# A change to a kernel

A Trainium2 kernel in raw Bass. Each change is traced through the code before it is run; then its result is given, and at the end why.

## The inputs

From the reference program:

~~~python
D_MODEL = 1024
BATCH = 1
SEQ = 512
DEPTH = 2
N_MIXERS = 3
N_A = len(range(0, DEPTH, N_MIXERS))
N_B = len(range(1, DEPTH, N_MIXERS))
N_C = len(range(2, DEPTH, N_MIXERS))
N_SUBLAYERS = 3
N_MOD = 3
CONV_WIDTH = 31
N_HEADS = 16
HEAD_DIM = D_MODEL // N_HEADS
Q_BLOCK = 128
POOL_WINDOWS = (2, 4, 8, 16)
POOL_GROUPS = len(POOL_WINDOWS)
POOL_GROUP_DIM = D_MODEL // POOL_GROUPS
D_FF = ((8 * D_MODEL // 3 + 127) // 128) * 128
EPS = 1e-6
kernel_name = "hybrid_conv_stickbreak_pool_macaron"
_drawn_inputs = setup_inputs
def setup_inputs(seed: int = 0) -> dict:
    key = jax.random.key(seed)
    ks = jax.random.split(key, 26)
    n = lambda k, shape, s: jax.random.normal(k, shape, jnp.float32) * s
    D, F, G = D_MODEL, D_FF, POOL_GROUP_DIM
    return {
        "x": n(ks[0], (BATCH, SEQ, D), 1.0),
        "c": n(ks[1], (BATCH, D), 1.0),
        "cond_w": n(ks[2], (D, D), D ** -0.5),
        "cond_b": n(ks[3], (D,), 0.02),
        "ada_w": n(ks[4], (DEPTH, D, N_SUBLAYERS * N_MOD * D), 0.1 * D ** -0.5),
        "ada_b": n(ks[5], (DEPTH, N_SUBLAYERS * N_MOD * D), 0.02),
        "norm_g": 1.0 + n(ks[6], (DEPTH, N_SUBLAYERS, D), 0.02),
        "ffn_w1": n(ks[7], (DEPTH, 2, D, F), D ** -0.5),
        "ffn_w3": n(ks[8], (DEPTH, 2, D, F), D ** -0.5),
        "ffn_w2": n(ks[9], (DEPTH, 2, F, D), F ** -0.5),
        "a_w_in": n(ks[10], (N_A, D, 2 * D), D ** -0.5),
        "a_b_in": n(ks[11], (N_A, 2 * D), 0.02),
        "a_dw": n(ks[12], (N_A, CONV_WIDTH, D), CONV_WIDTH ** -0.5),
        "a_dw_b": n(ks[13], (N_A, D), 0.02),
        "a_ln_g": 1.0 + n(ks[14], (N_A, D), 0.02),
        "a_ln_b": n(ks[15], (N_A, D), 0.02),
        "a_w_out": n(ks[16], (N_A, D, D), D ** -0.5),
        "a_b_out": n(ks[17], (N_A, D), 0.02),
        "b_w_qkv": n(ks[18], (N_B, D, 3 * D), D ** -0.5),
        "b_q_g": 1.0 + n(ks[19], (N_B, HEAD_DIM), 0.02),
        "b_k_g": 1.0 + n(ks[20], (N_B, HEAD_DIM), 0.02),
        "b_w_o": n(ks[21], (N_B, D, D), D ** -0.5),
        "p_w": n(ks[22], (N_C, POOL_GROUPS, G, G), G ** -0.5),
        "p_b": n(ks[23], (N_C, POOL_GROUPS, G), 0.02),
        "p_scale": 1.0 + n(ks[24], (N_C, D), 0.1),
    }
def setup_inputs(seed=0):
    import zlib
    import numpy as np
    out = dict(_drawn_inputs(seed))
    spreads = {}
    factors = {'cond_b': 8.0,
     'a_b_in': 4.394,
     'a_ln_g': 4.194,
     'a_ln_b': 4.71,
     'a_b_out': 2.816,
     'b_q_g': 8.0,
     'b_k_g': 22.63}
    for name, (base, spread) in spreads.items():
        noise = np.random.default_rng([zlib.crc32(name.encode()), seed]).standard_normal(out[name].shape)
        drawn = base * np.exp(spread * noise) if base else spread * noise
        out[name] = __import__('jax').numpy.asarray(drawn.astype(out[name].dtype))
    for name, factor in factors.items():
        out[name] = (out[name] * factor).astype(out[name].dtype)
    return out
~~~

## The kernel

This version passes the check below. Parts that the changes do not touch are left out, as marked.

~~~python
from contextlib import ExitStack
import numpy as np
import concourse.bass as bass
from concourse import mybir
F32 = mybir.dt.float32
F32R = mybir.dt.float32r
ALU = mybir.AluOpType
ACT = mybir.ActivationFunctionType
P = 128
S = 512
D = 1024
F = 2816
KD = D // P
KF = F // P
HF = KF // 2
W = 31
PB = [5] * KD
TV = [W - 4 * b for b in PB]
PB_AT = [4 * sum(PB[:c]) for c in range(KD)]
PBM = max(PB)
PIVOT = 4
# ... lines 22 to 27 left out
SLAB = KD * 2 * P
DOWN = HF * P
GW = 512
# ... lines 31 to 33 left out
N_UP = [0, 50, 88, 142]
N_DOWN = [n + KF for n in N_UP]
N_CONV = N_DOWN[0] + 2 * KD
N_OUT = N_CONV + KD
N_QKV = N_DOWN[2] + 2 * KD
# ... lines 39 to 48 left out
STEP0 = sum(START_ROWS)
Q_FFN = [6, 20, 31]
# ... lines 51 to 56 stand in the diff
        def sb(name, shape, dt=F32):
            return ctx.enter_context(nc.sbuf_tensor(name, shape, dt))
        def sem(name):
            return ctx.enter_context(nc.semaphore(name))
        x = sb("x", [P, KD, S])
        h_hi = sb("h_hi", [P, KD, S], F32R)
        h_lo = sb("h_lo", [P, KD, S], F32R)
        act_tmp = sb("act_tmp", [P, 2, S])
        with nc.sbuf_tensor("sq_tmp", [P, 2, S], F32) as sq_tmp:
            pass
        parts = sb("parts", [P, 2, S], F32R)
        ss = sb("ss", [P, S])
# ... lines 69 to 72 left out
        ones = sb("ones", [P, P])
        ones_r = sb("ones_r", [P, P], F32R)
        st_r = sb("st_r", [P, 4], F32R)
        vec = sb("vec", [P, NVEC])
        mods = sb("mods", [P, 2 * 9 * KD])
        e_pre = sb("e_pre", [P, KD])
        e_col = sb("e_col", [P, KD])
# ... lines 80 to 85 stand in the diff
        w0 = sb("w0", [P, 2, SLAB], F32R)
        raw = [raw0, None]
        wsp = [w0, None]
        with ExitStack() as scope:
            def ov(name, shape, dt=F32):
                return scope.enter_context(nc.sbuf_tensor(name, shape, dt))
# ... lines 92 to 94 left out
            g_hi = ov("g_hi", [P, KF, S], F32R)
            g_lo = ov("g_lo", [P, KF, S], F32R)
# ... lines 97 to 99 left out
        with ExitStack() as scope:
# ... lines 101 to 105 left out
            prod = ov("prod", [P, KD, S])
# ... lines 107 to 111 left out
        with ExitStack() as scope:
# ... lines 113 to 117 left out
            a_hi = ov("a_hi", [P, QL], F32R)
            a_lo = ov("a_lo", [P, QL], F32R)
            a_f = ov("a_f", [P, QL])
            qk = ov("qk", [P, 2 * KD, S])
# ... lines 122 to 127 stand in the diff
            y = ov("y", [32, 4, S])
            y_hi = ov("y_hi", [32, S], F32R)
            y_lo = ov("y_lo", [32, S], F32R)
            sel_f = ov("sel_f", [32, KD, P])
            con_f = ov("con_f", [P, 4, P])
            ind = ov("ind", [P, KD, 32])
        ps = ctx.enter_context(nc.psum_tensor("ps", [P, 8, S], F32))
        pair = [[ps[:, 0, :], ps[:, 1, :]], [ps[:, 2, :], ps[:, 3, :]]]
        down_ps = [ps[:, 4, :], ps[:, 5, :]]
        row = ps[:, 6, :]
# ... lines 138 to 147 left out
        raw_s = [sem("raw0_in"), sem("raw1_in")]
# ... lines 149 to 154 left out
        lo_done = sem("lo_done")
        slab_done = sem("slab_done")
# ... lines 157 to 162 left out
        mod_done = sem("mod_done")
# ... lines 164 to 176 left out
        gs_done = sem("gs_done")
        gate_done = sem("gate_done")
        rdiag_done = sem("rdiag_done")
        row_done = sem("row_done")
# ... lines 181 to 186 stand in the diff
        g_full = sem("g_full")
        ghi_done = sem("ghi_done")
        g_done = sem("g_done")
        x_done = sem("x_done")
        sig_done = sem("sig_done")
        u_done = sem("u_done")
# ... lines 193 to 208 left out
        qk_done = sem("qk_done")
        qksq_done = sem("qksq_done")
# ... lines 211 to 234 left out
        def vcol(name, i, n=1):
            return vec[:, VEC[name] + i:VEC[name] + i + n]
        def mod(layer, sub, which, i=0, n=KD):
            at = ((layer * 3 + sub) * 3 + which) * KD + i
            return mods[:, at:at + n]
        def f32(ap):
            return ap.bitcast(F32)
# ... lines 242 to 246 left out
        def restack(queue, c, groups):
# ... lines 248 to 251 left out
            for g in groups:
                for j in range(4):
                    at = TV[c] + PB[c] * j
                    queue.dma_start(u_blk[32 * j:32 * j + 32, c % 2, g, 0:n],
                                    u[32 * g:32 * g + 32, c % 2, at:at + n]).then_inc(ublk_s[c % 2], 16)
        def h_parts(m):
            return 4 * m + (4 if m > 2 else 0)
        def h_odd_parts(m):
# ... lines 260 to 265 stand in the diff
        def _(sp):
            def load(n, src, cols=SLAB):
                if n >= 2:
                    sp.wait_ge(lo_done, n - 1)
                sp.dma_start(raw[n % 2][:, 0:cols], src).then_inc(raw_s[n % 2], 16)
# ... lines 271 to 279 left out
            def ffn_loads(j):
                nb = Q_BODIES[j]
# ... lines 282 to 437 left out
        def _(act):
# ... lines 439 to 443 left out
            def square(m, c, src, ready, value):
# ... lines 445 to 447 left out
                act.activation(sq_tmp[:, c % 2, :], src, ACT.Square).then_inc(sq_done, 1)
# ... lines 449 to 451 left out
            def root(m):
                if m == 2:
                    act.wait_ge(vec_step, 4 * m + 1)
                    act.activation(st[:, 4:8], st[:, 0:4], ACT.Sqrt).then_inc(sqrt_done, 1)
                    return
# ... lines 457 to 465 stand in the diff
                        act.wait_ge(hsum_done, h_odd_parts(m) + c // 2 + 1)
# ... lines 467 to 488 stand in the diff
                            up_step(j, i, s, ada=True)
                if nb < 10:
                    with act.Fori(nb + 1, 10) as i:
                        for s in range(2):
                            up_step(j, i, s)
                for s in range(2):
                    up_step(j, 10, s, split=False, ada=(nb == 11))
                    hi(N_DOWN[j] + s, DOWN)
                if not last:
                    table()
                for d in range(KD):
                    if d < KD - 1:
                        hi(N_DOWN[j] + 2 * d + 2, DOWN)
                        hi(N_DOWN[j] + 2 * d + 3, DOWN)
                    elif not last:
# ... lines 504 to 509 stand in the diff
            act.activation(st[:, 21:22], ones[:, 0:1], ACT.Silu)
            act.wait_ge(mod_done, 2)
            act.activation(e_col[:, :], e_pre[:, :], ACT.Silu).then_inc(e_done, 1)
# ... lines 513 to 519 left out
            ffn(0, 1, N_CONV)
            root(1)
            h_his(1, 0, 1)
            def distance(c):
# ... lines 524 to 532 stand in the diff
                    act.wait_ge(dw_s, 32)
                    act.wait_ge(pad_done, 3)
                if c >= 1:
                    act.wait_ge(vodd_done, c)
                act.wait_ge(u_done, c + 1)
                act.activation(v_odd[:, :], u[:, c % 2, 1:1 + S], ACT.Copy, scale=dw[:, c, 1:2]).then_inc(tap_one, 1)
# ... lines 539 to 545 left out
            for c in range(KD):
                act.wait_ge(t_done, KD * 2 + c + 1)
                act.activation(t_buf(c), t_buf(c), ACT.Silu, scale=vcol("ln_g", c),
                               bias=vcol("ln_b", c)).then_inc(yact_done, 1)
                act.wait_ge(yact_done, c + 1)
                act.activation(h_hi[:, c, :], t_buf(c), ACT.Copy).then_inc(hhi_done, 1)
            def out_steps(n0, m, nxt):
                for i in range(4):
                    if i < 2:
                        hi(n0 + i + 2)
                    elif i == 2:
# ... lines 557 to 562 stand in the diff
            root(3)
            h_his(3, 0, 2)
            ffn(1, 4, N_UP[2])
# ... lines 566 to 573 left out
            for s in range(12):
                if s < 11:
                    hi(N_QKV + s + 2)
                if s < 8:
                    for c in (2 * s, 2 * s + 1):
                        act.wait_ge(qk_done, c + 1)
                        if c >= 2:
                            act.wait_ge(ind_done, c - 1)
                        act.activation(sq_tmp[:, c % 2, :], qk[:, c, :], ACT.Square).then_inc(qksq_done, 1)
                else:
                    act.wait_ge(slab_done, N_QKV + s + 1)
# ... lines 585 to 632 left out
        def _(dve):
            def lo(n, cols=SLAB):
                dve.wait_ge(hi_done, n + 1)
                dve.tensor_tensor(wsp[n % 2][:, 1, 0:cols], raw[n % 2][:, 0:cols], f32(wsp[n % 2][:, 0, 0:cols]), ALU.subtract) \
                    .then_inc(lo_done, 1)
# ... lines 638 to 659 left out
            def factor(m):
# ... lines 661 to 682 left out
                for part in range(2):
                    if part == 1:
                        dve.tensor_tensor(y0, sd, f32(st_r[:, :]), ALU.subtract).then_inc(facr_step, 1)
                    dve.wait_ge(facr_step, 2 * m + part + 1)
                    dve.tensor_tensor(
                        (fac_hi, fac_lo)[part].rearrange("p (c m) -> p c m", c=4),
# ... lines 689 to 701 stand in the diff
                    for b in (c, c + 1):
                        if b >= 4 and b % 2:
                            dve.wait_ge(h_odd_done, h_odd_parts(m) + b // 2 - 1)
                        elif b >= 4:
                            dve.wait_ge(h_done, h_parts(m) + b // 2 - 1)
                        dve.scalar_tensor_tensor(out=t_buf(b), in0=x[:, b, :], scalar=gs[:, b:b + 1],
                                                 in1=row, op0=ALU.mult, op1=ALU.mult).then_inc(t_done, 1)
                    dve.wait_ge(hhi_done, KD * m + c + 1)
# ... lines 710 to 715 stand in the diff
                dve.wait_ge(gate_done, k)
# ... lines 717 to 729 stand in the diff
                    dve.tensor_tensor(wsp[s][:, 1, :], raw[s][:, :], f32(wsp[s][:, 0, :]), ALU.subtract) \
                        .then_inc(lo_done, 1)
                else:
                    lo(N_DOWN[j] + s, DOWN)
                if ada:
                    q = Q_FFN[j] + i
                    if s == 0 and take:
# ... lines 737 to 752 stand in the diff
                        ada_take(Q_FFN[j] + nb - 1)
# ... lines 754 to 764 stand in the diff
                        lo(N_DOWN[j] + 2 * d + 3, DOWN)
                    if j == 0 and 1 <= d <= 6:
                        q, s = Q_DOWN + (d - 1) // 2, (d - 1) % 2
                        if s == 0:
                            ada_take(q - 1)
                        dve.wait_ge(ada_s, 16 * (2 * q - 11 + s))
# ... lines 771 to 776 stand in the diff
            for q in range(6):
                if q == 2:
# ... lines 779 to 787 left out
                ada_half(q, 1, stage[(2 * q + 1) % 6], act_tmp[:, q % 2, :], rows=START_ROWS[q] - 4)
            lo(N_UP[0])
# ... lines 790 to 798 stand in the diff
            for b in range(2):
                last = dve.memset(u[:, b, 0:W - 1], 0.0)
                last.then_inc(pad_done, 1)
            dve.drain().then_inc(pad_done, 1)
# ... lines 803 to 806 left out
            def taps(c, lo_t, hi_t):
                for t in range(lo_t, hi_t):
                    src = u[:, c % 2, t:t + S]
                    w = dw[:, c, t:t + 1]
                    dst = v[:, c, :] if t % 2 == 0 else v_odd[:, :]
# ... lines 812 to 820 left out
            def combine(c):
                dve.wait_ge(tapp_done, c + 1)
                dve.wait_ge(vodd_done, c + 1)
                dve.tensor_tensor(v[:, c, :], v[:, c, :], down_ps[c % 2], ALU.add).then_inc(v_done, 1)
            def from_pivot(c):
                dve.wait_ge(pivot_done, 1)
# ... lines 827 to 839 stand in the diff
                    lo(N_CONV + c + 2)
                taps(c, 1, 5)
# ... lines 842 to 871 left out
            for c in range(KD + 1):
                if c < KD:
# ... lines 874 to 876 left out
                    dve.tensor_tensor(t_buf(c), v[:, c, :], row, ALU.mult).then_inc(t_done, 1)
                if c + 5 < KD:
                    centre(c + 5)
                if c >= 1:
                    b = c - 1
                    dve.wait_ge(hhi_done, KD * 2 + b + 1)
                    dve.tensor_tensor(h_lo[:, b, :], t_buf(b), f32(h_hi[:, b, :]), ALU.subtract) \
                        .then_inc(h_done, 1)
            gate(0, 1, 2, 1.0)
            dve.tensor_tensor(gb[:, :], gt[:, :], vcol("b_out", 0, KD), ALU.mult).then_inc(gb_done, 1)
# ... lines 887 to 897 stand in the diff
                        dve.wait_ge(half_done, i)
# ... lines 899 to 912 stand in the diff
            def head_factors(g):
                dve.wait_ge(ind_done, KD * (g + 1))
                dve.tensor_scalar(y[:, 0, :], ps[0:32, 6 + g, :], 1.0 / HD, EPS, ALU.mult, ALU.add).then_inc(yv_done, 1)
# ... lines 916 to 918 left out
                dve.tensor_tensor(y[:, 3, :], y[:, 2, :], y[:, 2, :], ALU.mult).then_inc(yn_step, 1)
                dve.wait_ge(yn_step, 4 * g + 2)
                dve.scalar_tensor_tensor(out=y[:, 3, :], in0=y[:, 3, :], scalar=-0.5, in1=y[:, 0, :], op0=ALU.mult,
                                         op1=ALU.mult).then_inc(yn_step, 1)
# ... lines 923 to 930 left out
                dve.tensor_tensor(y_lo[:, :], y[:, 3, :], f32(y_hi[:, :]), ALU.subtract).then_inc(y_done, 1)
            def normalise(b):
                dve.wait_ge(bc_done, b + 1)
                dve.scalar_tensor_tensor(out=qk[:, b, :], in0=qk[:, b, :], scalar=vcol("qk_g", b // KD),
                                         in1=spread_bank(b), op0=ALU.mult, op1=ALU.mult).then_inc(qkn_done, 1)
# ... lines 936 to 942 stand in the diff
                    for b in range(2):
                        dve.wait_ge(vhi_done, 2 * (s - 8) + b + 1)
                        at = (slice(None), slice(2 * b, 2 * b + 2), slice(256 * (s - 8), 256 * (s - 7)))
                        dve.tensor_tensor(v_lo[at], pair[s % 2][b].rearrange("p (c n) -> p c n", c=2),
                                          f32(v_hi[at]), ALU.subtract).then_inc(vlo_done, 1)
# ... lines 948 to 1007 left out
            o_low(HEADS - 2)
# ... lines 1009 to 1018 stand in the diff
                        dve.wait_ge(half_done, 3 + i)
# ... lines 1020 to 1027 stand in the diff
            def triple(dst, a_hi_, a_lo_, b_hi_, b_lo_, start, stop):
                pe.matmul(dst, a_hi_, b_hi_, start=start, stop=False, skip_group_check=True)
                pe.matmul(dst, a_hi_, b_lo_, start=False, stop=False, skip_group_check=True)
                return pe.matmul(dst, a_lo_, b_hi_, start=False, stop=stop, skip_group_check=True)
            def two_chunks(slot, banks, m=None, between=None, at_k=2):
                w = wsp[slot]
                for k in range(KD):
                    if k == at_k and between:
                        between()
                    at = [slice((2 * k + b) * P, (2 * k + b + 1) * P) for b in range(2)]
                    if m is None:
                        for b in range(2):
                            last = triple(banks[b], w[:, 0, at[b]], w[:, 1, at[b]], h_hi[:, k, :], h_lo[:, k, :],
                                          k == 0, k == KD - 1)
                        continue
                    pe.wait_ge(hhi_done, KD * m + k + 1)
                    for b in range(2):
                        for part in range(2):
                            pe.matmul(banks[b], w[:, part, at[b]], h_hi[:, k, :], start=(k == 0 and part == 0),
                                      stop=False, skip_group_check=True)
                    if m == 2 or k % 2 == 0:
                        pe.wait_ge(h_done, h_parts(m) + (k if m == 2 else k // 2) + 1)
                    else:
                        pe.wait_ge(h_odd_done, h_odd_parts(m) + k // 2 + 1)
                    for b in range(2):
# ... lines 1053 to 1058 stand in the diff
                    for k in range(KD):
                        at = slice((2 * k + b) * P, (2 * k + b + 1) * P)
                        last = triple(banks[b], w[:, 0, at], w[:, 1, at], h_hi[:, k, :], h_lo[:, k, :],
                                      k == 0, k == KD - 1)
                    last.then_inc((half_done, slab_done)[b], 1)
            def stats(m):
                sums(m)
                spread(m)
            def sums(m):
                def add(src, first, sem_):
                    for c in range(4):
                        last = pe.matmul(row[:, c:c + 1], src[:, c * P:(c + 1) * P], ones[:, 0:1],
                                         start=(first and c == 0), stop=not first, skip_group_check=True)
                    if sem_ is not None:
                        last.then_inc(sem_, 1)
                pe.wait_ge(ss_step, ss_steps(m) + 6)
                add(ss, True, None)
                pe.wait_ge(sq_done, KD * m + KD)
                add(sq_tmp[:, 1, :], False, stat_done)
            def spread(m):
                pe.wait_ge(rdiag_done, 2 * m + 1)
                pe.matmul(row, ones_r[:, :], fac_hi, start=True, stop=False)
                pe.wait_ge(rdiag_done, 2 * m + 2)
                pe.matmul(row, ones_r[:, :], fac_lo, start=False, stop=True).then_inc(row_done, 1)
# ... lines 1083 to 1087 left out
            def ada_reduce_split(n):
                pe.wait_ge(accl_done, n)
                for c in range(4):
                    at = slice(c * P, (c + 1) * P)
# ... lines 1092 to 1114 left out
            def up_step(j, i, s, m, ada):
                pe.wait_ge(lo_done, N_UP[j] + 2 * i + s + 1)
                reduce_ = (lambda: ada_reduce_split(N_SPLIT[j] + i)) if ada and s == 1 else None
# ... lines 1118 to 1125 stand in the diff
                            up_step(j, i, s, None, True)
                if nb < 11:
                    with pe.Fori(nb + 1, 11) as i:
                        for s in range(2):
                            up_step(j, i, s, None, False)
                with pe.Fori(0, KD // 2) as i:
                    for s in range(2):
                        for half in range(2):
                            pe.wait_ge(lo_done, N_DOWN[j] + 4 * i + 2 * s + half + 1)
                            pe.wait_ge(g_done, KF * j + HF * (half + 1))
                            w = wsp[half]
                            for k in range(HF):
                                at = slice(k * P, (k + 1) * P)
                                f = HF * half + k
                                last = triple(down_ps[s], w[:, 0, at], w[:, 1, at], g_hi[:, f, :], g_lo[:, f, :],
                                              f == 0, f == KF - 1)
                            last.then_inc(slab_done, 1)
                    if j == 0:
                        ada_reduce(Q_DOWN - 1 + i, ada_acc)
                if j and nb == 11:
                    ada_reduce(Q_FFN[j] + 10, ada_acc)
# ... lines 1147 to 1149 left out
                start_group(q)
            sums(0)
# ... lines 1152 to 1163 stand in the diff
                    last = pe.matmul(dst[:, b:b + 1], src[:, b * P:(b + 1) * P], ones[:, 0:1],
                                     start=(start and b == 0), stop=stop, skip_group_check=True)
                return last
            def pivot():
                pe.wait_ge(vsum_step, PIVOT - 1)
                pe.matmul(pivot_row, ones[:, :], v_sum[:, :], start=True, stop=True)
                token_sums(pivot_ps, v_sum, True, True).then_inc(pivot_done, 1)
            def conv_taps(c):
# ... lines 1172 to 1175 left out
                for t in range(PB[c]):
                    for g in range(4):
                        at = (g * PB[c] + t) * 32
                        last = pe.matmul(ps[32 * g:32 * g + 32, 4 + c % 2, :], taps_w[:, c % 2, at:at + 32],
                                         u_blk[:, c % 2, g, t:t + S], start=(t == 0), stop=(t == PB[c] - 1),
                                         skip_group_check=True)
# ... lines 1182 to 1197 left out
            token_sums(ln_sq, prod[:, KD - 1, :], False, True).then_inc(stat_done, 1)
            spread(2)
            for i in range(4):
                pe.wait_ge(lo_done, N_OUT + i + 1)
                if i >= 2:
                    pe.wait_ge(x_done, KD + 2 * (i - 1))
                if i == 0:
# ... lines 1205 to 1215 stand in the diff
                pe.matmul(ps[0:32, 6 + c // KD, :], ind[:, c % KD, :], sq_tmp[:, c % 2, :], start=(c % KD == 0),
                          stop=(c % KD == KD - 1)).then_inc(ind_done, 1)
# ... lines 1218 to 1222 left out
                pe.matmul(spread_bank(b), w, y_hi[:, :], start=True, stop=False)
                pe.matmul(spread_bank(b), w, y_lo[:, :], start=False, stop=True).then_inc(bc_done, 1)
# ... lines 1225 to 1232 stand in the diff
                        dst = pair[s % 2][c // 2][:, 256 * (c % 2):256 * (c % 2) + 256]
                        for k in range(KD):
                            at = slice(2 * P * k, 2 * P * (k + 1))
# ... lines 1236 to 1238 left out
                    last.then_inc(slab_done, 1)
# ... lines 1240 to 1308 left out
            for k in range(KD):
# ... lines 1310 to 1312 left out
                for b in range(2):
                    at = slice((2 * k + b) * P, (2 * k + b + 1) * P)
                    last = triple(pair[0][b], wsp[0][:, 0, at], wsp[0][:, 1, at], h_hi[:, k, :], h_lo[:, k, :],
                                  k == 0, k == KD - 1)
            last.then_inc(slab_done, 1)
            for i in range(1, 4):
                pe.wait_ge(lo_done, N_WO + i + 1)
# ... lines 1320 to 1326 stand in the diff
    from concourse.bass_utils import run_bass_kernel_spmd
    a = {k: np.asarray(v) for k, v in inputs.items()}
# ... lines 1329 to 1339 left out
    ada = np.concatenate([slabs(a["cond_w"], 4, GW), slabs(a["ada_w"][0], 4, GW), slabs(a["ada_w"][1], 4, GW)])
# ... lines 1341 to 1370 left out
~~~

## The check

Each version is built for the chip and then run in the instruction-level simulator with its race detector on. The run must end, and the outputs must be finite and agree with the reference within bounds. A version can fail by a data race, a semaphore race, a deadlock, NaN or inf, wrong values, a read of memory that it has not written, or a refusal by the build. The simulator fills memory that was never written with NaN and refuses most reads of bytes that still belong to an earlier tile. The race detector takes semaphore waits and drains, with what follows from them, as order. Queue order serves between TensorE's matmuls and transposes, except in the row-tile case below; on another engine it does not order a compute instruction's write after an earlier compute instruction's read, whatever the distance. It also counts as data races, when nothing orders them, two engines on one PSUM bank and 32-partition quadrant, reads included; two matmuls from different row tiles of one tiling mode into one bank and quadrant; and two Pool instructions in which different Q7 cores both read or both write the same 16 partitions, the cores being counted from each operand's start partition. A wait on an engine's compute instruction covers its earlier compute instructions. Most reads of SBUF or PSUM bytes last written under another tensor's name are refused, padding included.

## Change 1, to the kernel above

~~~diff
--- before.py
+++ after.py
@@ -51,6 +51,10 @@
 Q_BODIES = [11, 11, 7, 0]
 N_SPLIT = [0, 10, 20]
 Q_DOWN = 17
+ENTRY = {1: 0, 3: 1, 4: 2, 5: 3, 6: 4}
+FIRST = {1: N_CONV, 3: N_UP[1], 4: N_UP[2], 5: N_QKV, 6: N_UP[3]}
+FFN_ENTRY = [None, 3, 4, 6]
+MODS = {1: (0, 1), 3: (0, 2), 4: (1, 0), 5: (1, 1), 6: (1, 2)}
 def trunk(nc, x_in, up_in, down_in, mix_in, ada_in, vec_in, dw_in, dwb_in, con_in, ind_in, sel_in, out):
     ctx = ExitStack()
     with ctx:
@@ -80,6 +84,7 @@
         gs = sb("gs", [P, KD])
         gb = sb("gb", [P, KD])
         gt = sb("gt", [P, KD])
+        b0 = sb("b0", [P, 2])
         st = sb("st", [P, 32])
         eps_col = st[:, 22:23]
         raw0 = sb("raw0", [P, SLAB])
@@ -122,6 +127,12 @@
             v_hi = ov("v_hi", [P, 4, D], F32R)
             v_lo = ov("v_lo", [P, 4, D], F32R)
             con = ov("con", [P, 4, P], F32R)
+        with ExitStack() as scope:
+            ov("pad_e", [P, 4 * SLAB])
+            e_hi = ov("e_hi", [P, KD, S], F32R)
+            e_lo = ov("e_lo", [P, KD, S], F32R)
+            ov("pad_f", [P, 2 * (KF - KD) * S - 2 * S])
+            up_tmp = [ov(f"up_tmp{i}", [P, S])[:, :] for i in range(2)]
         with ExitStack() as scope:
             ov("pad_d", [P, 3 * SLAB])
             sel = ov("sel", [32, KD, P], F32R)
@@ -181,6 +192,14 @@
         t_done = sem("t_done")
         hhi_done = sem("hhi_done")
         hsum_done = sem("hsum_done")
+        ehi_done = sem("ehi_done")
+        elo_done = sem("elo_done")
+        e_used = sem("e_used")
+        shift_step = sem("shift_step")
+        bias_sum = sem("bias_sum")
+        bias_done = sem("bias_done")
+        fac_kept = sem("fac_kept")
+        u0_done = sem("u0_done")
         h_done = sem("h_done")
         h_odd_done = sem("h_odd_done")
         silu_done = sem("silu_done")
@@ -260,6 +279,10 @@
             return 4 * m - (4 if m > 2 else 0)
         def ss_steps(m):
             return 6 * m
+        def entry(m):
+            return (e_hi, e_lo) if m in (3, 6) else (h_hi, h_lo)
+        shift_acc = act_tmp[:, 1, 0:2 * P]
+        bias_ps = ps[:, 7, 16:18]
         def t_buf(c):
             return (sq_tmp if c % 4 >= 2 else act_tmp)[:, c % 2, :]
         @block.sync
@@ -457,9 +480,18 @@
                 act.wait_ge(stat_done, m + 1)
                 act.activation(st[:, 4:8], row[:, 0:4], ACT.Sqrt, bias=eps_col, scale=1.0 / D) \
                     .then_inc(sqrt_done, 1)
+            def entry_high(m, c):
+                if c == 0:
+                    act.wait_ge(gs_done, (m if m < 2 else m - 1) + 1)
+                act.activation(entry(m)[0][:, c, :], x[:, c, :], ACT.Copy, scale=gs[:, c:c + 1]).then_inc(ehi_done, 1)
             def h_his(m, layer, sub):
                 for c in range(KD):
                     act.wait_ge(t_done, KD * m + c + 1)
+                    if m and entry(m)[0] is h_hi:
+                        if c < KD - 1:
+                            act.wait_ge(e_used, (KD - 1) * ENTRY[m] + c + 1)
+                        else:
+                            act.wait_ge(slab_done, FIRST[m] + 1)
                     shift = mod(layer, sub, 0, c, 1)
                     if c % 2:
                         act.activation(t_buf(c), t_buf(c), ACT.Identity, bias=shift).then_inc(hsum_done, 1)
@@ -467,22 +499,29 @@
                         act.activation(h_hi[:, c, :], t_buf(c), ACT.Copy).then_inc(hhi_done, 1)
                     else:
                         act.activation(h_hi[:, c, :], t_buf(c), ACT.Identity, bias=shift).then_inc(hhi_done, 1)
-            def up_step(j, i, s, split=True, ada=False):
+            def up_step(j, i, s, split=True, ada=False, first=None):
                 n = N_UP[j] + 2 * i + s
                 if ada and s == 0:
                     act.wait_ge(ada_step, 8 * (Q_FFN[j] + i) + (STEP0 - 48))
                     act.activation(acc_hi, ada_acc[:, :], ACT.Copy).then_inc(acch_done, 1)
-                act.wait_ge(slab_done, n + 1)
-                act.activation(act_tmp[:, s, :], pair[s][0], ACT.Silu).then_inc(silu_done, 1)
+                tmp = act_tmp[:, s, :]
+                if first:
+                    tmp = up_tmp[0]
+                    act.wait_ge(u0_done, 2 * ENTRY[first] + 1)
+                    act.wait_ge(bias_done, ENTRY[first] + 1)
+                    act.activation(tmp, tmp, ACT.Silu, bias=b0[:, 0:1]).then_inc(silu_done, 1)
+                else:
+                    act.wait_ge(slab_done, n + 1)
+                    act.activation(tmp, pair[s][0], ACT.Silu).then_inc(silu_done, 1)
                 act.wait_ge(g_full, KF * j + 2 * i + s + 1)
-                act.activation(g_hi[:, 2 * i + s, :], act_tmp[:, s, :], ACT.Copy).then_inc(ghi_done, 1)
+                act.activation(g_hi[:, 2 * i + s, :], tmp, ACT.Copy).then_inc(ghi_done, 1)
                 if split:
                     act.wait_ge(raw_s[s], 16 * (N_UP[j] // 2 + 2) + 16 * i)
                     act.activation(wsp[s][:, 0, :], raw[s][:, :], ACT.Copy).then_inc(hi_done, 1)
             def ffn(j, m, nxt, last=False):
                 nb = Q_BODIES[j]
                 for s in range(2):
-                    up_step(j, 0, s)
+                    up_step(j, 0, s, first=FFN_ENTRY[j] if s == 0 else None)
                 if nb:
                     with act.Fori(1, min(nb + 1, 10)) as i:
                         for s in range(2):
@@ -504,6 +543,7 @@
                         hi(nxt)
                     if not last:
                         square(m, d, x[:, d, :], x_done, KD * max(0, m - 2) + d + 1)
+                        entry_high(m, d)
                 if not last:
                     hi(nxt + 1)
             act.wait_ge(ones_done, 2)
@@ -524,9 +564,14 @@
                 act.wait_ge(cen_done, c + 1)
                 act.activation(prod[:, c, :], prod[:, c, :], ACT.Square).then_inc(sq_done, 1)
             for c in range(KD):
-                act.wait_ge(slab_done, N_CONV + c + 1)
-                act.activation(act_tmp[:, c % 2, :], pair[c % 2][1], ACT.Sigmoid, bias=vcol("b_in", KD + c)) \
-                    .then_inc(sig_done, 1)
+                if c == 0:
+                    act.wait_ge(u0_done, 1)
+                    act.wait_ge(bias_done, 3)
+                    act.activation(prod[:, 0, :], prod[:, 0, :], ACT.Sigmoid, bias=b0[:, 1:2]).then_inc(sig_done, 1)
+                else:
+                    act.wait_ge(slab_done, N_CONV + c + 1)
+                    act.activation(act_tmp[:, c % 2, :], pair[c % 2][1], ACT.Sigmoid, bias=vcol("b_in", KD + c)) \
+                        .then_inc(sig_done, 1)
                 if c < KD - 1:
                     hi(N_CONV + c + 2)
                 if c == 0:
@@ -557,6 +602,7 @@
                         hi(nxt)
                     for d in (2 * i, 2 * i + 1):
                         square(m, d, x[:, d, :], x_done, KD * (m - 2) + d + 1)
+                        entry_high(m, d)
                 hi(nxt + 1)
             table()
             out_steps(N_OUT, 3, N_UP[1])
@@ -689,13 +735,48 @@
                         ident[:, :].rearrange("p (c m) -> p c m", c=1).broadcast_to((P, 4, P)),
                         (f32(st_r[:, :]), y0)[part].rearrange("p (c m) -> p c m", m=1).broadcast_to((P, 4, P)),
                         ALU.mult).then_inc(rdiag_done, 1)
-            def h_lows(m, layer, sub):
+            def gains(m, layer, sub):
                 dve.wait_ge(mod_done, 2 + 18 * layer + 6 * sub + 4)
                 dve.scalar_tensor_tensor(out=gs[:, :], in0=mod(layer, sub, 1), scalar=1.0,
                                          in1=vcol("norm_g", (3 * layer + sub) * KD, KD), op0=ALU.add,
                                          op1=ALU.mult).then_inc(gs_done, 1)
+            def entry_low(m, c):
+                dve.wait_ge(ehi_done, KD * ENTRY[m] + c + 1)
+                e = entry(m)
+                dve.scalar_tensor_tensor(out=e[1][:, c, :], in0=x[:, c, :], scalar=gs[:, c:c + 1],
+                                         in1=f32(e[0][:, c, :]), op0=ALU.mult, op1=ALU.subtract).then_inc(elo_done, 1)
+            def shift_sums(m):
+                n = FIRST[m]
+                dve.wait_ge(raw_s[0], 16 * (n // 2 + 1))
+                for k in range(KD):
+                    src, w = raw[0][:, 2 * k * P:2 * (k + 1) * P], mod(*MODS[m], 0, k, 1)
+                    if k == 0:
+                        dve.tensor_scalar(shift_acc, src, w, None, ALU.mult).then_inc(shift_step, 1)
+                    else:
+                        dve.wait_ge(shift_step, KD * ENTRY[m] + k)
+                        dve.scalar_tensor_tensor(out=shift_acc, in0=src, scalar=w, in1=shift_acc, op0=ALU.mult,
+                                                 op1=ALU.add).then_inc(shift_step, 1)
+            def keep_bias(m):
+                dve.wait_ge(bias_sum, ENTRY[m] + 1)
+                if m == 1:
+                    for b in range(2):
+                        dve.tensor_tensor(b0[:, b:b + 1], bias_ps[:, b:b + 1], vcol("b_in", KD * b), ALU.add) \
+                            .then_inc(bias_done, 1)
+                    dve.drain().then_inc(bias_done, 1)
+                else:
+                    dve.tensor_copy(b0[:, :], bias_ps).then_inc(bias_done, 1)
+            def first_factor(m, dst, src):
+                if src is pair[0][0] or src is pair[0][1]:
+                    dve.wait_ge(slab_done, FIRST[m] + 1)
+                dve.wait_ge(fac_kept, ENTRY[m] + 1)
+                return dve.tensor_tensor(dst, src, ss[:, :], ALU.mult)
+            def h_lows(m, layer, sub):
                 if m:
                     factor(m)
+                    lo(FIRST[m] + 1)
+                    keep_bias(m)
+                else:
+                    gains(m, layer, sub)
                 dve.wait_ge(gs_done, (m if m < 2 else m - 1) + 1)
                 dve.wait_ge(row_done, m + 1)
                 for c in range(0, KD, 2):
@@ -710,6 +791,8 @@
                     dve.scalar_tensor_tensor(out=h_lo[:, c, :], in0=t_buf(c), scalar=mod(layer, sub, 0, c, 1),
                                              in1=f32(h_hi[:, c, :]), op0=ALU.add, op1=ALU.subtract) \
                         .then_inc(h_done, 1)
+                if m:
+                    dve.tensor_copy(ss[:, :], row).then_inc(fac_kept, 1)
             def gate(layer, sub, k, factor_):
                 dve.wait_ge(mod_done, 2 + 18 * layer + 6 * sub + 6)
                 dve.tensor_scalar(gt[:, :], mod(layer, sub, 2), 1.0, factor_, ALU.add, ALU.mult).then_inc(gate_done, 1)
@@ -717,13 +800,23 @@
             def x_add(d, src):
                 dve.scalar_tensor_tensor(out=x[:, d, :], in0=src, scalar=gt[:, d:d + 1], in1=x[:, d, :],
                                          op0=ALU.mult, op1=ALU.add).then_inc(x_done, 1)
-            def up_step(j, i, s, ada, split=True, take=True):
+            def up_step(j, i, s, ada, split=True, take=True, first=None):
                 n = N_UP[j] + 2 * i + s
                 f = KF * j + 2 * i + s
-                dve.wait_ge(silu_done, f + 1)
-                dve.tensor_tensor(act_tmp[:, s, :], act_tmp[:, s, :], pair[s][1], ALU.mult).then_inc(g_full, 1)
+                tmp = act_tmp[:, s, :]
+                if first:
+                    tmp = up_tmp[0]
+                    first_factor(first, up_tmp[0], pair[0][0]).then_inc(u0_done, 1)
+                    first_factor(first, up_tmp[1], pair[0][1]).then_inc(u0_done, 1)
+                    dve.wait_ge(silu_done, f + 1)
+                    dve.wait_ge(u0_done, 2 * ENTRY[first] + 2)
+                    dve.scalar_tensor_tensor(out=tmp, in0=up_tmp[1], scalar=b0[:, 1:2], in1=tmp, op0=ALU.add,
+                                             op1=ALU.mult).then_inc(g_full, 1)
+                else:
+                    dve.wait_ge(silu_done, f + 1)
+                    dve.tensor_tensor(tmp, tmp, pair[s][1], ALU.mult).then_inc(g_full, 1)
                 dve.wait_ge(ghi_done, f + 1)
-                dve.tensor_tensor(g_lo[:, 2 * i + s, :], act_tmp[:, s, :], f32(g_hi[:, 2 * i + s, :]),
+                dve.tensor_tensor(g_lo[:, 2 * i + s, :], tmp, f32(g_hi[:, 2 * i + s, :]),
                                   ALU.subtract).then_inc(g_done, 1)
                 if split:
                     dve.wait_ge(hi_done, n + 3)
@@ -737,16 +830,20 @@
                         ada_take(q - 1)
                     dve.wait_ge(ada_s, 16 * (2 * q - 11 + s))
                     ada_half(q, s, ada_raw, ada_acc[:, :])
-            def ffn(j, k, layer, sub, nxt, last=False):
+            def ffn(j, k, layer, sub, nxt, last=False, m=None):
                 nb = Q_BODIES[j]
                 if nb:
                     for s in range(2):
-                        up_step(j, 0, s, True, take=False)
+                        up_step(j, 0, s, True, take=False, first=FFN_ENTRY[j] if s == 0 else None)
+                elif FFN_ENTRY[j]:
+                    for s in range(2):
+                        up_step(j, 0, s, False, first=FFN_ENTRY[j] if s == 0 else None)
+                if nb:
                     with dve.Fori(1, min(nb, 10)) as i:
                         for s in range(2):
                             up_step(j, i, s, True)
                 if nb < 10:
-                    with dve.Fori(nb, 10) as i:
+                    with dve.Fori(max(nb, 1), 10) as i:
                         for s in range(2):
                             up_step(j, i, s, False)
                     if nb:
@@ -754,11 +851,17 @@
                 for s in range(2):
                     up_step(j, 10, s, nb == 11, split=False)
                 gate(layer, sub, k, 0.5)
+                if m:
+                    gains(m, *MODS[m])
                 for d in range(KD):
                     if d < KD - 1:
                         lo(N_DOWN[j] + 2 * d + 2, DOWN)
                     elif not last:
+                        if m:
+                            shift_sums(m)
                         lo(nxt)
+                    if m and d >= 1:
+                        entry_low(m, d - 1)
                     dve.wait_ge(slab_done, N_DOWN[j] + 2 * d + 2)
                     x_add(d, down_ps[d % 2])
                     if d < KD - 1:
@@ -771,6 +874,8 @@
                         ada_half(q, s, ada_raw, ada_acc[:, :])
                 if nb == 11:
                     ada_take(Q_FFN[j] + 10 if j else Q_DOWN + 2)
+                if m:
+                    entry_low(m, KD - 1)
             dve.wait_ge(ones_done, 2)
             dve.tensor_copy(ones_r[:, :], ones[:, :]).then_inc(ones_done, 1)
             dve.wait_ge(vec_s, 32)
@@ -790,9 +895,8 @@
             ada_take(5)
             h_lows(0, 0, 0)
             lo(N_UP[0] + 1)
-            ffn(0, 1, 0, 0, N_CONV)
+            ffn(0, 1, 0, 0, N_CONV, m=1)
             h_lows(1, 0, 1)
-            lo(N_CONV + 1)
             for j in range(4):
                 b = slice(32 * j, 32 * j + 32)
                 dve.tensor_copy(eye_blk[b, :], ident[b, b]).then_inc(eye_done, 1)
@@ -827,13 +931,19 @@
                 dve.wait_ge(v_done, c + 1)
                 dve.scalar_tensor_tensor(out=prod[:, c, :], in0=pivot_row, scalar=-1.0 / (PIVOT * P), in1=v[:, c, :],
                                          op0=ALU.mult, op1=ALU.add).then_inc(cen_done, 1)
+            first_factor(1, prod[:, 0, :], pair[0][1]).then_inc(u0_done, 1)
+            first_factor(1, prod[:, 1, :], pair[0][0]).then_inc(u0_done, 1)
             for c in range(KD):
                 dve.wait_ge(sig_done, c + 1)
                 if c >= 2:
                     dve.wait_ge(ublk_s[c % 2], 256 * (c // 2))
                     dve.wait_ge(tap_one, c - 1)
-                dve.scalar_tensor_tensor(out=u[:, c % 2, W - 1:], in0=pair[c % 2][0], scalar=vcol("b_in", c),
-                                         in1=act_tmp[:, c % 2, :], op0=ALU.add, op1=ALU.mult).then_inc(u_done, 1)
+                value, bias, gate_ = pair[c % 2][0], vcol("b_in", c), act_tmp[:, c % 2, :]
+                if c == 0:
+                    dve.wait_ge(u0_done, 2)
+                    value, bias, gate_ = prod[:, 1, :], b0[:, 0:1], prod[:, 0, :]
+                dve.scalar_tensor_tensor(out=u[:, c % 2, W - 1:], in0=value, scalar=bias, in1=gate_, op0=ALU.add,
+                                         op1=ALU.mult).then_inc(u_done, 1)
                 dve.wait_ge(u_done, c + 1)
                 taps(c, 0, 1)
                 if c < KD - 1:
@@ -887,11 +997,13 @@
             dve.wait_ge(gb_done, 1)
             for d in range(KD):
                 dve.tensor_scalar(x[:, d, :], x[:, d, :], gb[:, d:d + 1], None, ALU.add).then_inc(bo_step, 1)
+            gains(3, 0, 2)
             dve.wait_ge(bo_step, KD)
             for i in range(4):
                 if i < 2:
                     lo(N_OUT + i + 2)
                 elif i == 2:
+                    shift_sums(3)
                     lo(N_UP[1])
                 for b in range(2):
                     if b == 0 and i >= 1:
@@ -899,14 +1011,14 @@
                     else:
                         dve.wait_ge(slab_done, N_OUT + i + 1)
                     x_add(2 * i + b, pair[i % 2][b])
+                    if i or b:
+                        entry_low(3, 2 * i + b - 1)
+            entry_low(3, KD - 1)
             h_lows(3, 0, 2)
-            lo(N_UP[1] + 1)
-            ffn(1, 3, 0, 2, N_UP[2])
+            ffn(1, 3, 0, 2, N_UP[2], m=4)
             h_lows(4, 1, 0)
-            lo(N_UP[2] + 1)
-            ffn(2, 4, 1, 0, N_QKV)
+            ffn(2, 4, 1, 0, N_QKV, m=5)
             h_lows(5, 1, 1)
-            lo(N_QKV + 1)
             dve.wait_ge(con_s, 48)
             dve.tensor_copy(con[:, :, :], con_f[:, :, :]).then_inc(conr_done, 1)
             dve.tensor_copy(sel[:, :, :], sel_f[:, :, :]).then_inc(conr_done, 1)
@@ -936,7 +1048,12 @@
             for s in range(12):
                 n = N_QKV + s
                 dve.wait_ge(slab_done, n + 1)
-                if s < 8:
+                if s == 0:
+                    for b in range(2):
+                        first_factor(5, qk[:, b, :], pair[0][b]).then_inc(u0_done, 1)
+                        dve.wait_ge(u0_done, 2 * ENTRY[5] + b + 1)
+                        dve.tensor_scalar(qk[:, b, :], qk[:, b, :], b0[:, b:b + 1], None, ALU.add).then_inc(qk_done, 1)
+                elif s < 8:
                     for b in range(2):
                         dve.tensor_copy(qk[:, 2 * s + b, :], pair[s % 2][b]).then_inc(qk_done, 1)
                 else:
@@ -1009,10 +1126,12 @@
             lo(N_WO + 1)
             o_low(HEADS - 1)
             gate(1, 1, 5, 1.0)
+            gains(6, 1, 2)
             for i in range(4):
                 if i < 2:
                     lo(N_WO + i + 2)
                 elif i == 2:
+                    shift_sums(6)
                     lo(N_UP[3])
                 for b in range(2):
                     if b == 0 and i >= 1:
@@ -1020,8 +1139,10 @@
                     else:
                         dve.wait_ge(slab_done, N_WO + i + 1)
                     x_add(2 * i + b, pair[i % 2][b])
+                    if i or b:
+                        entry_low(6, 2 * i + b - 1)
+            entry_low(6, KD - 1)
             h_lows(6, 1, 2)
-            lo(N_UP[3] + 1)
             ffn(3, 6, 1, 2, None, last=True)
         @block.tensor
         def _(pe):
@@ -1053,6 +1174,34 @@
                         last = pe.matmul(banks[b], w[:, 0, at[b]], h_lo[:, k, :], start=False, stop=(k == KD - 1),
                                          skip_group_check=True)
                 return last
+            def first_slab(m):
+                hi_, lo_ = entry(m)
+                w = wsp[0]
+                if m in (3, 6):
+                    pe.wait_ge(x_done, KD * (m - 2) + KD - 2)
+                for k in range(KD):
+                    if k == 2:
+                        sums(m)
+                    if k == 5:
+                        spread(m)
+                        bias_sums(m)
+                    pe.wait_ge(ehi_done, KD * ENTRY[m] + k + 1)
+                    pe.wait_ge(elo_done, KD * ENTRY[m] + k + 1)
+                    for b in range(2):
+                        at = slice((2 * k + b) * P, (2 * k + b + 1) * P)
+                        last = triple(pair[0][b], w[:, 0, at], w[:, 1, at], hi_[:, k, :], lo_[:, k, :],
+                                      k == 0, k == KD - 1)
+                    if k < KD - 1:
+                        last.then_inc(e_used, 1)
+                return last
+            def bias_sums(m):
+                pe.wait_ge(shift_step, KD * (ENTRY[m] + 1))
+                if m in (1, 4):
+                    pe.wait_ge(mod_done, (Q_DOWN + 2 if m == 1 else Q_FFN[1] + 10) + 1)
+                for b in range(2):
+                    last = pe.matmul(bias_ps[:, b:b + 1], shift_acc[:, b * P:(b + 1) * P], ones[:, 0:1], start=True,
+                                     stop=True, skip_group_check=True)
+                last.then_inc(bias_sum, 1)
             def two_chunks_in_turn(slot, banks):
                 w = wsp[slot]
                 for b in range(2):
@@ -1118,8 +1267,12 @@
                 two_chunks(s, pair[s], m, reduce_).then_inc(slab_done, 1)
             def ffn(j, m):
                 nb = Q_BODIES[j]
-                up_step(j, 0, 0, m, False)
-                up_step(j, 0, 1, None, False)
+                if m:
+                    pe.wait_ge(lo_done, N_UP[j] + 1)
+                    first_slab(m).then_inc(slab_done, 1)
+                else:
+                    up_step(j, 0, 0, m, False)
+                up_step(j, 0, 1, m if m else None, False)
                 if nb:
                     with pe.Fori(1, min(nb + 1, 11)) as i:
                         for s in range(2):
@@ -1152,12 +1305,14 @@
             start_group(4)
             start_group(5, lambda: spread(0))
             ffn(0, 0)
-            stats(1)
             def conv_in(c):
                 pe.wait_ge(lo_done, N_CONV + c + 1)
                 if c >= 2:
                     pe.wait_ge(u_done, c - 1)
-                two_chunks(c % 2, pair[c % 2], 1 if c == 0 else None, pivot if c == PIVOT + 1 else None, 4) \
+                if c == 0:
+                    first_slab(1).then_inc(slab_done, 1)
+                    return
+                two_chunks(c % 2, pair[c % 2], 1 if c == 1 else None, pivot if c == PIVOT + 1 else None, 4) \
                     .then_inc(slab_done, 1)
             def token_sums(dst, src, start, stop):
                 for b in range(4):
@@ -1205,11 +1360,8 @@
                     two_chunks(0, pair[0], 2).then_inc(slab_done, 1)
                 else:
                     two_chunks_in_turn(i % 2, pair[i % 2])
-            stats(3)
             ffn(1, 3)
-            stats(4)
             ffn(2, 4)
-            stats(5)
             def head_sums(c):
                 pe.wait_ge(con_s, 48)
                 pe.wait_ge(qksq_done, c + 1)
@@ -1225,8 +1377,10 @@
             for s in range(12):
                 n = N_QKV + s
                 pe.wait_ge(lo_done, n + 1)
-                if s < 8:
-                    two_chunks(s % 2, pair[s % 2], 5 if s == 0 else None).then_inc(slab_done, 1)
+                if s == 0:
+                    first_slab(5).then_inc(slab_done, 1)
+                elif s < 8:
+                    two_chunks(s % 2, pair[s % 2], 5 if s == 1 else None).then_inc(slab_done, 1)
                 else:
                     w = wsp[s % 2]
                     for c in range(4):
@@ -1320,7 +1474,6 @@
                 if i >= 2:
                     pe.wait_ge(x_done, 4 * KD + 2 * (i - 1))
                 two_chunks_in_turn(i % 2, pair[i % 2])
-            stats(6)
             ffn(3, 6)
 def kernel(**inputs):
     import concourse.bacc as bacc
~~~

### Trace

1. Diff inventory, in order.
 - Tables ENTRY, FIRST, FFN_ENTRY, MODS; new `b0`; a new overlay scope with `e_hi`, `e_lo`, `up_tmp`; eight semaphores; `entry`, `shift_acc` (act_tmp[:,1,0:256]), `bias_ps` (bank 7, columns 16:18).
 - ACT: `entry_high`; waits in `h_his`; Silu of step 0 from `up_tmp[0]`; sigmoid c=0 from `prod[:,0]`.
 - DVE: `gains` split out, `entry_low`, `shift_sums`, `keep_bias`, `first_factor`, copy of `row` into `ss`, earlier `lo(FIRST+1)`, changed ffn trips, QKV s=0.
 - PE: `first_slab`, `bias_sums`; the stats(1), (3) to (6) calls removed, h waits moved to the second slab.

2. Algebra. The old input is x·gs·row + shift. `first_slab` forms W·(x·gs), the token factor is multiplied afterwards, and the W·shift term comes from `shift_sums`. Raw columns 2kP to 2(k+1)P hold both chunks of k, and shift column k has the same rows on its partitions. The ones matmul sums partitions into one value per output channel. Conv adds `b_in` 0 to bank 0's bias and `b_in` KD to bank 1's, matching value and gate. FFN bank 0 goes through Silu and bank 1 multiplies. This agrees with the old result.

3. Overlay. `pad_e` is 4·2048 = 8192 words, e_hi and e_lo 4096 each, `pad_f` 28·512−1024 = 13312, up_tmp 1024: 30720 words. The FFN scope's g arrays are 22528 words, so the total matches if 8192 words precede them; those lines are left out. Then e_hi/e_lo lie on g_hi 0..15, and up_tmp on g_lo 20, 21. `b0` adds only 8 bytes of data; the full total cannot be formed.

4. Is the alias with g ordered? For m=3, g_hi[0] is written after Silu, which needs `u0_done`, which needs `slab_done` 51, after all PE reads of e. The g_lo[20] write at step 10 follows silu_done of that step, reached through PE slabs whose lo came after step 0's read. At m=4 the up_tmp write follows slab_done 89, after ffn 1's down matmuls. PE reads each row of g only after that row is rewritten under g's name.

5. Mixer regions. e_hi at m=3 is written after x_done 9. That needs slab 46 complete, hence every h row from v, and PE's earlier ln_sq matmuls. At m=6 the Wo slab likewise follows the attention matmuls. For conv, prod 0 and 1 are first written by `first_factor(1)` and later overwritten by centring, behind u_done.

6. Counter `bias_done`. m=1 increments three times, the others once: values 3, 4, 5, 6, 7. Silu of m=3 waits only for 2, already met by m=1; m=4 waits for 3, m=6 for 5. Is b0 read stale? ACT also waits `u0_done` 2·ENTRY+1: 3 for m=3. u0 totals are 2, 4, 6, 8, 10. The third increment is DVE's first_factor(3), issued after keep_bias(3), and a wait covers DVE's earlier instructions. DVE's own b0 reads follow waits for u0_done 4 (m=3) and 7, 8 (m=5). Conv waits for 3 on ACT and u0_done 2 on DVE. The short numbers are redundant, so no stale read follows.

7. Other counters. gs_done: gains 0, 1, 3, 4, 5, 6 give 1..6, equal to the waits. e_used is seven per entry; c=7 uses slab_done FIRST+1. ehi and elo are eight per entry. fac_kept is one each. FIRST values 38, 50, 88, 126, 142 are all even, so raw[0] and count n/2+1 are right: 50 gives 26·16. gains wait for mod_done 12, 18, 24, 30, 36, which cover the shifts read by shift_sums.

8. `shift_acc` lifetime. It is written at d=7 or i=2; at d=7 act_tmp[:,1]'s last readers are done: ACT through ghi_done, DVE through g_done into PE slabs. Consecutive accumulations wait shift_step. PE reads it in bias_sums; DVE's t_buf(1) overwrite comes after `keep_bias`, which waits bias_sum. Load of the next raw[0] waits lo, issued after shift_sums.

9. Entry overwrite. For m=1, 4, 5, first_slab reads h_hi/h_lo while h_his writes the final h_hi. ACT waits e_used c+1 for each row, and slab_done for row 7. DVE's h_lo write waits hhi_done, so inherits that. The odd-row writer's lines are left out; its result requires the new h_hi. No unordered write shows.

10. Deadlock at m=1. PE: k=0,1; `sums(1)` waits squares 16, thus x_done 8, thus the last down slab, already issued. k=2..4 need elo 5. `spread` waits rdiag, from factor, from ACT root after stat_done. DVE issues entry_low(7) and factor before it waits for bias_sum, so no cycle. lo(39) needs hi(39), which ACT issues before root. bias_sums waits mod_done 20, provided by ada_take(19) at ffn's end, before h_lows. For m=4 the value is 31, for ada_take(30).

11. Deadlock at m=3. DVE i=2: shift_sums waits load 50, which waits lo_done 49, given at i=0. lo(50) waits ACT's hi(50), behind squares 2, 3, which need x_done 12, given at i=1. entry_low(1) at i=1 needs ehi 2, from ACT i=0. PE i=3 waits x_done 12. Progress holds; m=6 has the same shape.

12. PSUM. With stats removed, could first_slab write pair[0] while DVE reads it? For m=3 the explicit wait is 8+6 = 14, covering rows 4, 5, the last in pair[0]; for m=6 it is 32+6 = 38. For m=1, 4, 5 pair[0]'s last reads precede g_done. The second slab writes pair[1] only after hhi_done, beyond all x_add. Bank 7: DVE reads after bias_sum; earlier takes are covered by shift_step or the mod_done wait. The two start=True matmuls clear has_written bits, not data, as the Trainium skill's PSUM page states, so column 16 survives. Bank 6: next PE writers follow fac_kept through qk_done, `vsum_step` or later sums.

13. `ss`. The copy from row comes after row_done, after PE's sums read ss. first_factor waits fac_kept. The next visible need for ss is a later norm.

14. Trips. DVE j=3: step 0, then Fori(1,10), then 10: eleven. ACT and PE give the same. j=1: step 0, Fori(1,10), step 10. QKV s=0 increments qk_done twice, and qk is biased after u0_done 7 and 8. [P,1] scalars, Copy with a scale column and PSUM reads of a single tensor input are legal on their engines.

15. Weighing. The suspicious `bias_done` numbers are backed by u0_done, and the riskiest new access, h_hi overwritten under first_slab, is closed by `act.wait_ge(e_used, (KD - 1) * ENTRY[m] + c + 1)`. Residual risk sits in the left-out region waits and ada_take. The forecast is a pass.

Verdict before the run: it passes the check (chance of passing: 84 in 100).

### Result

The version failed with a data race.

~~~text
RaceCondition: Single-core race (core 0)
WRITE(sq_tmp) without proper synchronization with prior op READ(sq_tmp) which is Pool instruction #104, but this WRITE is only synchronized with Pool instructions through #102.
Prior Instruction I-844 :  PL TensorTensor wait:S[hhi_done]>=48 out=[dt.float32r@h_lo_set+3584:[[4096, 128], [1, 512]]] in=[dt.float32@sq_tmp_set+512:[[1024, 128], [1, 512]], dt.float32@h_hi_set+3584:[[4096, 128], [1, 512]]] op=AluOpType.subtract  update:S[h_odd_done]++1
Current Instruction I-1932 : ACT Activation wait:S[qk_done]>=2 out=[dt.float32@sq_tmp_set+512:[[1024, 128], [1, 512]]] in=[dt.float32@qk_set+512:[[8192, 128], [1, 512]], 0, 1, 0] func=ActivationFunctionType.Square  update:S[qksq_done]++1
~~~

## Trying a fix

The read is Pool's `h_lo` row 7 of norm 5: `hhi_done` 48 is 5·8 + 8, and `t_buf(7)` is `sq_tmp[:, 1, :]`. The write is ACT's Square of `qk` chunk 1. ACT knows Pool only through #102, likely row 3, which DVE awaits before writing `t_buf(7)`. Formerly QKV slab 0 waited for every odd row, so `qk_done` 2 implied #104. The line `first_slab(5).then_inc(slab_done, 1)` removes that: slab 0 awaits entry rows only, and the odd rows are awaited at s == 1. A repair that keeps this buffer must put #104 before this Square. Waiting in ACT at c == 1 leaves slab 0 early. Chunk 0's buffer was read by DVE, covered by `qk_done`; the FFN and conv reuses of `act_tmp[:, 1, :]` follow their second slabs.

~~~diff
--- before.py
+++ after.py
@@ -624,4 +624,6 @@
                     for c in (2 * s, 2 * s + 1):
                         act.wait_ge(qk_done, c + 1)
+                        if c == 1:
+                            act.wait_ge(h_odd_done, h_odd_parts(5) + 4)
                         if c >= 2:
                             act.wait_ge(ind_done, c - 1)
~~~

`h_odd_parts(5) + 4` is 20, the value that row 7's Pool subtraction of norm 5 gives, so ACT's chunk 1 Square and its later writes of `sq_tmp` follow that read. Pool needs only `hhi_done` 48, which ACT has already issued, so no cycle arises; no space is added. What remains is a second fault behind this one, most likely at norm 6, where the entry tensors overlay attention memory whose lines are partly left out. A pass is likely. Chance of passing: 84 in 100.

The patched version passed the check.

The run confirms that the added wait orders the reported pair and that the check finds no second fault; the patched version was not run on a chip. It cures the fault: 20 is the count of row 7, the last odd row of norm 5, so no more order is added than needed. QKV slab 0 still starts before the shifted rows are ready, and the change stays whole. Given up is only the overlap of ACT's second Square, and what ACT has queued behind it, with Pool's last subtraction. The wait could equally stand in DVE before the second `qk_done` of s == 0. "Pool needs only `hhi_done` 48" rests on left-out Pool lines.

## Why change 1 failed

The Trainium skill's architecture page gives the rule: engines run in parallel, and unsynchronised access to one memory is a real hazard. Before the change `two_chunks(..., 5 if s == 0 else None)` protected the scratch, though its waits were there for PE's operands. Without them a chip could get a wrong `h_lo` row 7, since no wait ensures that Pool reads first.

The trace in hindsight. Step 9 went wrong. It said of the odd-row writer that "its result requires the new h_hi. No unordered write shows." It followed the target rows of `h_hi` and `h_lo`, and not the scratch `t_buf` that this writer reads. Step 14 then accepted QKV s=0 from the `u0_done` values, without asking what ACT's Square into `sq_tmp` still relied on.

The printed code was enough to raise the doubt. For odd b from 5 on, DVE waits for `h_odd_done` before it rewrites `t_buf(b)`, so that counter marks the end of reads of the scratch by something other than DVE. The last such wait in norm 5 is for 18 of 20. Square for c=1 reuses the bytes of `t_buf(7)`, and the diff moved the full wait from slab 0 to slab 1.

Step 15 ranked the overwrite of `h_hi` as the riskiest access and so missed this one. The order that step 9 gives for `h_hi` itself, through `e_used`, holds.

To carry over. When a change removes a wait on another engine or moves it later, list every later access, read or write, that was ordered through that wait. Include reuse of the scratch buffers which that other engine reads, not only the operands of the instruction that waited.
